# A change to a kernel

A Trainium2 kernel in Tile for eight cores. Each change is traced through the code before it is run; then its result is given, and at the end why.

## The inputs

From the reference program:

~~~python
D_MODEL = 2048
BATCH = 1
SEQ = 256
DEPTH = 1
CHUNK = 64
D_MIX = D_MODEL
D_ATTN = D_MIX // 2
D_POOL = D_MIX - D_ATTN
HEAD_DIM = 128
N_HEADS = D_ATTN // HEAD_DIM
POOL_WINDOWS = (2, 4, 8, 16)
N_POOL_GROUPS = len(POOL_WINDOWS)
POOL_GROUP_DIM = D_POOL // N_POOL_GROUPS
D_FF = ((8 * D_MODEL // 3 + 127) // 128) * 128
Q_BLOCK = 128
N_MOD = 9
D_IN_PROJ = 3 * D_ATTN + N_HEADS + D_POOL
EPS = 1e-6
kernel_name = "hybrid_fox_pool_macaron_block"
_drawn_inputs = setup_float32
def setup_float32(seed: int = 0) -> dict:
    key = jax.random.key(0)
    ks = jax.random.split(key, 20)
    L = DEPTH
    return {
        "x": _nrm(ks[0], (BATCH, SEQ, D_MODEL), 1.0),
        "c": _nrm(ks[1], (BATCH, D_MODEL), 1.0),
        "w_ada": _nrm(ks[2], (L, D_MODEL, N_MOD * D_MODEL), 0.5 * D_MODEL ** -0.5),
        "b_ada": _nrm(ks[3], (L, N_MOD * D_MODEL), 0.02),
        "ffn1_norm_g": 1.0 + _nrm(ks[4], (L, D_MODEL), 0.05),
        "ffn1_w_in": _nrm(ks[5], (L, D_MODEL, 2 * D_FF), D_MODEL ** -0.5),
        "ffn1_w_out": _nrm(ks[6], (L, D_FF, D_MODEL), D_FF ** -0.5),
        "mix_norm_g": 1.0 + _nrm(ks[7], (L, D_MODEL), 0.05),
        "w_in": _nrm(ks[8], (L, D_MODEL, D_IN_PROJ), D_MODEL ** -0.5),
        "b_forget": jax.random.uniform(ks[9], (L, N_HEADS), jnp.float32, 1.0, 4.0),
        "q_norm_g": 1.0 + _nrm(ks[10], (L, HEAD_DIM), 0.05),
        "k_norm_g": 1.0 + _nrm(ks[11], (L, HEAD_DIM), 0.05),
        "pool_w": _nrm(ks[12], (L, N_POOL_GROUPS, POOL_GROUP_DIM, POOL_GROUP_DIM), POOL_GROUP_DIM ** -0.5),
        "pool_scale": 1.0 + _nrm(ks[13], (L, D_POOL), 0.1),
        "w_out": _nrm(ks[14], (L, D_MIX, D_MODEL), D_MIX ** -0.5),
        "ffn2_norm_g": 1.0 + _nrm(ks[15], (L, D_MODEL), 0.05),
        "ffn2_w_in": _nrm(ks[16], (L, D_MODEL, 2 * D_FF), D_MODEL ** -0.5),
        "ffn2_w_out": _nrm(ks[17], (L, D_FF, D_MODEL), D_FF ** -0.5),
        "final_norm_g": 1.0 + _nrm(ks[18], (D_MODEL,), 0.05),
    }
def setup_float32(seed=0):
    import zlib
    import numpy as np
    out = dict(_drawn_inputs(seed))
    spreads = {}
    factors = {'b_ada': 2.884,
     'ffn1_norm_g': 7.48,
     'mix_norm_g': 5.109,
     'q_norm_g': 8.0,
     'k_norm_g': 8.0,
     'pool_scale': 2.864,
     'ffn2_norm_g': 7.303}
    for name, (base, spread) in spreads.items():
        noise = np.random.default_rng([zlib.crc32(name.encode()), seed]).standard_normal(out[name].shape)
        drawn = base * np.exp(spread * noise) if base else spread * noise
        out[name] = __import__('jax').numpy.asarray(drawn.astype(out[name].dtype))
    for name, factor in factors.items():
        out[name] = (out[name] * factor).astype(out[name].dtype)
    return out
def setup_inputs():
    return {k: jnp.asarray(v).astype(jnp.bfloat16) for k, v in setup_float32(0).items()}
~~~

## The kernel

This version passes the check below. Parts that the changes do not touch are left out, as marked.

~~~python
import concourse.bass as bass
from concourse import mybir
BF = mybir.dt.bfloat16
F32 = mybir.dt.float32
I32 = mybir.dt.int32
AF = mybir.ActivationFunctionType
ALU = mybir.AluOpType
AX = mybir.AxisListType
GROUPS = [list(range(8))]
FF = 688
EPS = 1e-6
# ... lines 12 to 18 stand in the diff
        "c": (None, a),
        "w_ada": (None, a, None),
        "ffn1_w_out": (None, a, None),
        "ffn2_w_out": (None, a, None),
        "b_forget": (None, a),
    }
def kernel(tc, ins, outs):
    nc = tc.nc
    out = outs[0]
    V, A, T, P = nc.vector, nc.scalar, nc.tensor, nc.gpsimd
    pid = nc.sync.partition_id()
    grp = pid // 2
    vgrp = nc.vector.partition_id() // 2
    def mm(o, l, r, start, stop):
        return T.matmul(o, l, r, start=start, stop=stop)
    with tc.sbuf_pool(name="const", bufs=1) as cp, tc.sbuf_pool(
        name="wts", bufs=1
    ) as wp, tc.sbuf_pool(name="act", bufs=1) as ap_, tc.psum_pool(
        name="ps", bufs=1
    ) as pp:
        def bank(i, shape=(128, 512), dt=F32, name="bk"):
            return pp.tile(list(shape), dt, name=f"{name}{i}", tag=f"b{i}", bufs=1)
        gath = [
            cp.tile([36, len(g), 512], BF, name=f"gath{i}")
            for i, g in enumerate(AG_GROUPS)
        ]
        rs = [cp.tile([128, 2048], BF, name=f"rs{h}") for h in range(2)]
        hz = [cp.tile([128, 128, 16], BF, name=f"hz{h}") for h in range(2)]
        ofull = [hz[h][:].rearrange("p t k -> p (t k)").rearrange("p (r f) -> p r f", r=8) for h in range(2)]
        shared = [t[:] for t in gath + rs + hz]
        coll = tc.collective(replica_groups=GROUPS, shared_outs=shared, sems=26)
        cc = coll.__enter__()
        nsem = [0]
        def send(dst, src, acquire=None, **pat):
            sem = cc.sems[nsem[0]]
            nsem[0] += 1
            inc = cc.remote_dma_broadcast_einops(dst, src, remote_sem=sem, **pat)
            cc.wait_inc(sem, inc, acquire=[acquire if acquire is not None else dst])
# ... lines 57 to 59 left out
        def wdma(o, i, rate=330.0):
# ... lines 61 to 65 left out
            while j >= 0 and ahead < 2.4:
                ahead += wdmas[j][1]
                j -= 1
            if j >= 0:
                tc.add_manual_dep(
                    d.ins,
                    wdmas[j][0].ins.name,
# ... lines 73 to 79 left out
        xin, zns = [], []
        def load_x(h):
            t = wp.tile([128, 2048], BF, name=f"x{h}", tag="wo", bufs=6)
            zns.append(wp.tile([128, 2048], BF, name=f"zn{h}", tag="wo", bufs=6))
            nc.sync.dma_start(out=t[:], in_=ins["x"][0, h * 128 : h * 128 + 128, :])
            xin.append(t)
        ada_src = ins["w_ada"][0].rearrange("(k p) n -> p k n", p=128)
        ada_w = {}
        def load_ada(c):
            t = wp.tile([128, 2, 2048], BF, name="ada", bufs=3)
            for q in range(4):
                wdma(
                    t[:, :, q * 512 : q * 512 + 512],
                    ada_src[:, :, c * 2048 + q * 512 : c * 2048 + q * 512 + 512],
                )
            ada_w[c] = t
        def load_win(name):
            src = ins[name][0].rearrange("(k p) (two n) -> p k two n", p=128, two=2)
            ts = []
            for k in range(16):
                t = wp.tile([128, 2, FF], BF, name="win", bufs=16)
                for a in range(2):
                    wdma(t[:, a, :], src[:, k, a, bass.ds(pid * FF, FF)])
                ts.append(t)
            return ts
        def load_wo(name):
            src = ins[name][0]
            ts = []
            for o, n in KT:
                t = wp.tile([128, 2048], BF, name="wo", bufs=6)
                for q in range(2):
                    wdma(t[0:n, q * 1024 : q * 1024 + 1024], src[o : o + n, q * 1024 : q * 1024 + 1024])
                ts.append(t)
            return ts
        cv = cp.tile([2, 128], BF, name="cv")
        A.dma_start(out=cv[:], in_=ins["c"][0, :].rearrange("(k p) -> k p", p=128))
# ... lines 116 to 145 stand in the diff
        nc.sync.dma_start(out=bfg[:], in_=ins["b_forget"][0:1, 0:1].to_broadcast([128, 1]))
        gfin = cp.tile([128, 256], BF, name="gfin")
        for b in range(8):
            nc.sync.dma_start(
                out=gfin[b * 16 : b * 16 + 16, :],
                in_=ins["final_norm_g"][b * 256 : b * 256 + 256]
                .unsqueeze(0)
                .to_broadcast([16, 256]),
            )
        vi = cp.tile([128, 128], F32, name="vi")
        P.iota(vi[:], [[1, 128]], base=0, channel_multiplier=-1, allow_small_or_imprecise_dtypes=True)
        ri = cp.tile([36, 1], I32, name="ri")
        P.iota(ri[:], [[0, 1]], base=0, channel_multiplier=1)
        fi = cp.tile([128, 128], F32, name="fi")
        P.iota(fi[:], [[1, 128]], base=1, channel_multiplier=0, allow_small_or_imprecise_dtypes=True)
        vm = cp.tile([128, 128], I32, name="vm")
        P.iota(vm[:], [[1, 128]], base=128, channel_multiplier=-1)
        bi = cp.tile([128, 128], F32, name="bi")
        P.iota(bi[:], [[1, 8], [0, 16]], base=0, channel_multiplier=0, allow_small_or_imprecise_dtypes=True)
        ident = cp.tile([128, 128], BF, name="ident")
        V.tensor_scalar(ident[:], vi[:], 0.0, None, op0=ALU.is_equal)
        rif = cp.tile([36, 1], F32, name="rif")
        V.tensor_scalar(ri[:], ri[:], 3, None, op0=ALU.bitwise_and)
        V.tensor_copy(rif[:], ri[:])
        sel4 = cp.tile([36, 4], BF, name="sel4")
        V.tensor_scalar(sel4[:], fi[0:36, 0:4], -1.0, rif[:, 0:1], op0=ALU.add, op1=ALU.is_equal)
        epsb = cp.tile([128, 1], F32, name="epsb")
        V.memset(epsb[:], EPS)
        def rsqrt(dst, src, n, scale, E=V):
            w = ap_.tile([128, 2, n], F32, name=f"rsq{n}", bufs=4)
            m, t, y = w[:, 0, :], w[:, 1, :], dst
            E.tensor_scalar(m, src, -0.5 * scale, -0.5 * EPS, op0=ALU.mult, op1=ALU.add)
# ... lines 178 to 184 stand in the diff
                    E.scalar_tensor_tensor(y, t, 1.5, y, op0=ALU.add, op1=ALU.mult)
                else:
# ... lines 187 to 231 stand in the diff
                    T.matmul(
                        pa[32 * a : 32 * a + 32, :],
                        cb[:, k, :],
                        ada_w[c][:, k, a * 512 : a * 512 + 512],
                        start=k == 0,
# ... lines 237 to 244 stand in the diff
                    parts[i][0:128:32, 0 : j + 1, :].rearrange("p c f -> p (c f)"),
                    acquire=gath[i][0:32, :, :],
# ... lines 247 to 262 stand in the diff
                if c % 3 == 0:
                    V.tensor_copy(modc[:, c, :], pm[:, j, :])
                elif c % 3 == 1:
                    s = c // 3
                    V.scalar_tensor_tensor(
                        modc[:, c, :], pm[:, j, :], 1.0, gcol[:, s * 16 : s * 16 + 16],
                        op0=ALU.add, op1=ALU.mult,
# ... lines 270 to 278 stand in the diff
                    V.tensor_scalar(
                        h1[h][:, k, :], src, modc[:, 1, k : k + 1], modc[:, 0, k : k + 1],
                        op0=ALU.mult, op1=ALU.add,
                    )
                else:
                    A.activation(
# ... lines 285 to 291 stand in the diff
        def own_x(b):
            px = bank(b, (128, 16, 32), BF, "px")
            for k in range(16):
                T.transpose(px[:, k, :], xo[:, k * 128 : k * 128 + 128], ident[0:32, 0:32])
            V.tensor_copy(x32[:], px[:].rearrange("p k (h t) -> p h t k", h=2))
        def ffn_in(pw, lhs, w, k):
            for (o, n), p in zip(CB, pw):
                mm(p[:, 0 : 2 * n], lhs(k), w[k][:, :, o : o + n], k == 0, k == 15)
        def ffn_act(pw):
            a = ap_.tile([128, FF], BF, name="actv", bufs=2)
            for (o, n), p in zip(CB, pw):
                s = ap_.tile([128, 256], F32, name="silu", bufs=2)
# ... lines 304 to 324 stand in the diff
        def y_tile():
            return ap_.tile([128, 2048], BF, name="y", bufs=2)
        def rs_send(h, y, i):
            c = slice(i * 1024, i * 1024 + 1024)
            send(rs[h][:, c], y[:, c], rearrange="R (S t) f -> S (R t) f", sizes={"t": 16})
        sel16 = cp.tile([128, 16], BF, name="sel16")
# ... lines 331 to 337 stand in the diff
            for k in range(16):
                mm(ps[:, :, k], rs[h][:, k * 128 : k * 128 + 128], sel16[:], True, True)
            V_.tensor_mul(t[:], ps, modc[:, 3 * s + 2, :].unsqueeze(1).to_broadcast([128, 16, 16]))
            V_.tensor_add(x32[:, h], x32[:, h], t[:])
            V_.tensor_mul(q[:], x32[:, h], x32[:, h])
            V_.tensor_reduce(r[:], q[:], axis=AX.X, op=ALU.add)
            return r
        def chain2(h, s, bk, r):
            mm(bk[:, 256:272], ones[:], r[:], True, True)
            rr = ap_.tile([128, 16], F32, name="rr", bufs=2)
            rsqrt(rr[:], bk[:, 256:272], 16, 1.0 / 2048)
            return rr
        def chain3(h, s, rr):
            xs = ap_.tile([128, 16, 16], F32, name="xs", bufs=2)
            hl = ap_.tile([128, 16, 16], BF, name="hl", bufs=2)
            bc = lambda c: modc[:, c, :].unsqueeze(1).to_broadcast([128, 16, 16])
            V.tensor_mul(xs[:], x32[:, h], bc(3 * s + 1))
            V.tensor_mul(xs[:], xs[:], rr[:].unsqueeze(2).to_broadcast([128, 16, 16]))
            V.tensor_add(hl[:], xs[:], bc(3 * s))
            send(
                hz[h][:].rearrange("p t k -> p (t k)").rearrange("p (r f) -> p r f", r=8),
                hl[:].rearrange("p t k -> p (t k)"),
                acquire=hz[h][:],
                repeat="R p f -> S p R f",
            )
        lh1 = [lambda k, h=h: h1[h][:, k, :] for h in range(2)]
        lhh = [lambda k, h=h: hz[h][:, :, k] for h in range(2)]
        wA = [bank(i, name="w") for i in (0, 1, 2)]
        wB = None
# ... lines 367 to 373 stand in the diff
                if wB is None:
                    wB = [bank(i, name="w") for i in (3, 4, 5)]
                ffn_in(wB, lh1[1], win1, kb)
                kb += 1
        aA = ffn_act(wA)
        V.tensor_scalar(vm[:], vm[:], 15, None, op0=ALU.bitwise_and)
        V.tensor_scalar(sel16[:], vm[:, 0:16], 0.0, None, op0=ALU.is_equal)
# ... lines 381 to 391 stand in the diff
            for j in range(4):
# ... lines 393 to 414 stand in the diff
        wdma(wu[:, :, 256:257], msrc[:, :, bass.ds(pid + 3072, 1)])
        qsrc = ins["w_in"][0][:, 0:3072].rearrange("(k p) (three n) -> p k three n", p=128, three=3)
        for k in range(0, 16, 4):
            for i in range(3):
                wdma(wqkv[:, k : k + 4, i, :], qsrc[:, k : k + 4, i, bass.ds(pid * 128, 128)], 180.0)
            wdma(wu[:, k : k + 4, 0:256], msrc[:, k : k + 4, bass.ds(grp * 256 + 3080, 256)])
        wpool = wp.tile([128, 2, 128], BF, name="wpool")
        wdma(
            wpool[:],
            ins["pool_w"][0].rearrange("g (i c) d -> c (g i) d", i=2)[
                :, bass.ds(grp * 2, 2), bass.ds((pid % 2) * 128, 128)
            ],
        )
        wmo = wp.tile([128, 2, 2048], BF, name="wmo", bufs=1)
        for i in range(2):
            for q in range(2):
                wdma(
                    wmo[:, i, q * 1024 : q * 1024 + 1024],
                    ins["w_out"][0, bass.ds(pid * 128 + i * 1024, 128), q * 1024 : q * 1024 + 1024],
                )
        def out_j(y, h, aT, w, j, b):
            o = bank(b, name="o")
            for k in range(6):
                n = KT[k][1]
                mm(o[:], aT[0:n, k, :], w[k][0:n, j * 512 : j * 512 + 512], k == 0, k == 5)
# ... lines 440 to 458 stand in the diff
        cmask = cp.tile([128, 128], BF, name="cmask")
        V.tensor_scalar(cmask[:], vi[:], 0.0, NEG, op0=ALU.is_gt, op1=ALU.mult)
        nb = cp.tile([128, 1], F32, name="nb")
        V.tensor_copy(nb[:], bfg[:])
# ... lines 463 to 472 stand in the diff
        wc = cp.tile([128, 3], F32, name="wc")
        V.tensor_copy(wc[:, 0:1], wt[:, bass.ds(vgrp, 1)])
        V.reciprocal(wc[:, 1:2], wc[:, 0:1])
        V.tensor_scalar(wc[:, 2:3], wc[:, 0:1], -128.0, None, op0=ALU.add)
        band = cp.tile([128, 3, 128], BF, name="band")
        bt = cp.tile([128, 2, 128], F32, name="bt")
        V.tensor_scalar(bt[:, 0, :], vi[:], wc[:, 0:1], None, op0=ALU.is_lt)
        V.scalar_tensor_tensor(bt[:, 0, :], vi[:], 0.0, bt[:, 0, :], op0=ALU.is_ge, op1=ALU.mult)
        V.scalar_tensor_tensor(band[:, 1, :], bt[:, 0, :], wc[:, 1:2], ident[:], op0=ALU.mult, op1=ALU.subtract)
        V.tensor_scalar(bt[:, 1, :], fi[:], wc[:, 0:1], None, op0=ALU.min)
        V.reciprocal(bt[:, 1, :], bt[:, 1, :])
        V.tensor_mul(bt[:, 0, :], bt[:, 0, :], bt[:, 1, :])
        V.tensor_sub(band[:, 0, :], bt[:, 0, :], ident[:])
        V.tensor_scalar(band[:, 2, :], vi[:], wc[:, 2:3], wc[:, 1:2], op0=ALU.is_lt, op1=ALU.mult)
        kT = cp.tile([128, 2, 128], BF, name="kT")
# ... lines 488 to 499 stand in the diff
            z = ap_.tile([128, 4], F32, name="zf", bufs=2)
            for i in range(2):
# ... lines 502 to 508 stand in the diff
            V.tensor_scalar(qk[:, 0, :], pq[:, 0:128], ss[:, 2:3], None, op0=ALU.mult)
            V.tensor_scalar(qk[:, 1, :], pq[:, 128:256], ss[:, 3:4], None, op0=ALU.mult)
            V.scalar_tensor_tensor(z[:, 3:4], z[:, 0:1], 0.0, z[:, 2:3], op0=ALU.max, op1=ALU.add)
            V.tensor_copy(nlf[:, h, 0, :], z[:, 3:4].to_broadcast([128, 128]))
            V.tensor_sub(nlf[:, h, 1, :], z[:, 3:4].to_broadcast([128, 128]), nlf[:, h, 0, :])
            A.activation(uu[:, h, :], pu[:, 0:256], AF.Copy)
            V.tensor_copy(vv[:, h, :], pq[:, 256:384])
            return qk
        def attn2(h, qk, b):
            pt = bank(b, (128, 2, 128), BF, "pqt")
            for i in range(2):
                T.transpose(pt[:, i, :], qk[:, i, :], ident[:])
            qT = ap_.tile([128, 128], BF, name="qT", bufs=2)
            V.tensor_scalar(qT[:], pt[:, 0, :], gq[:, 0:1], None, op0=ALU.mult)
            A.activation(kT[:, h, :], pt[:, 1, :], AF.Copy, scale=gcol[:, 49:50])
            return qT
        def attn3(h, qT, b):
            n = h + 1
            N = 128 * n
            S = bank(b, (128, 256), F32, "S")
            tr2 = tri[:].rearrange("p a b -> p (a b)")
            for lo in range(2):
                mm(S[:, 0:N], nlf[:, 0, lo, :], tr2[:, 0:N], lo == 0, False)
                if h:
                    mm(S[:, 128:256], nlf[:, 1, lo, :], tri[:, 0, :], False, False)
            mm(S[:, N - 128 : N], ident[:], cmask[:], False, False)
# ... lines 535 to 541 stand in the diff
            V.tensor_scalar(pn[:, 0:n, :].rearrange("p a b -> p (a b)"), pr[:, 0:N], st[:, 2:3], None, op0=ALU.mult)
            return pn
        def pool1(h, mixT, b1, b2):
            pp1 = bank(b1, (128, 2, 128), F32, "pp1")
            for i in range(2):
                mm(pp1[:, i, :], uu[:, h, i * 128 : i * 128 + 128], band[:, h, :], True, h == 0)
                if h:
                    mm(pp1[:, i, :], uu[:, 0, i * 128 : i * 128 + 128], band[:, 2, :], False, True)
            pT = ap_.tile([128, 2, 128], BF, name="pT", bufs=2)
            A.activation(pT[:], pp1[:], AF.Copy)
            pp2 = bank(b2, (128, 128), F32, "pp2")
# ... lines 553 to 565 stand in the diff
            V.tensor_copy(mixT[:, 0, :], po[:])
        def mix_out(h, mixT, banks):
            y = y_tile()
            for j in range(4):
# ... lines 570 to 610 stand in the diff
        rg = cp.tile([36, 2], F32, name="rg")
        for hf in range(2):
            V.tensor_scalar(rg[:, hf : hf + 1], rif[:], 2.0, float(hf), op0=ALU.mult, op1=ALU.add)
            V.tensor_scalar(selg[:, hf, :], bi[0:36, :], rg[:, hf : hf + 1], None, op0=ALU.is_equal)
        gate = cp.tile([128, 256], F32, name="gate")
        xf = cp.tile([128, 2, 256], F32, name="xf")
        def to_rows(h, b):
            xc = ap_.tile([128, 2, 8, 16], F32, name="xc", bufs=1)
            V.tensor_copy(xc[:], x32[:, h].rearrange("p t (b j) -> p j b t", j=2))
            pr = bank(b, (128, 256), F32, "rows")
            for j in range(2):
                mm(pr[:, j * 128 : j * 128 + 128], xc[:, j].rearrange("p b t -> p (b t)"), identf[:], True, True)
            V.tensor_copy(xf[:, h, :], pr[:])
        wA = [bank(i, name="w") for i in (0, 1, 2)]
        wB = None
# ... lines 626 to 639 stand in the diff
                    wB = [bank(i, name="w") for i in (3, 4, 5)]
# ... lines 641 to 657 stand in the diff
        def fin_send(h, y):
            send(
                rs[h][:].rearrange("p (r f) -> p r f", r=8), y[:],
                acquire=rs[h][:],
                rearrange="R (S t) (b f) -> S (b t) R f", sizes={"t": 16, "b": 8},
            )
# ... lines 664 to 682 stand in the diff
            V.tensor_add(xf[:, h, :], xf[:, h, :], t[:])
            V.scalar_tensor_tensor(
                junk[:], xf[:, h, :], 1.0, xf[:, h, :], op0=ALU.mult, op1=ALU.mult, accum_out=ss[:, 0:1]
            )
            return bk, ss
        def fin2(h, bk, ss):
            mm(bk[:, 256:257], s2[:], ss[:, 0:1], True, True)
            rsqrt(ss[:, 1:2], bk[:, 256:257], 1, 1.0 / 2048)
            o = ap_.tile([128, 256], BF, name="on", bufs=2)
            V.scalar_tensor_tensor(o[:], xf[:, h, :], ss[:, 1:2], gfin[:], op0=ALU.mult, op1=ALU.mult)
            send(ofull[h], o[:], acquire=hz[h][:], repeat="R (b t) f -> S (R t) b f", sizes={"t": 16})
        def fin3(h):
            for q in range(2):
                c = slice(q * 1024, q * 1024 + 1024)
                (nc.scalar if h and q else nc.sync).dma_start(
                    out=out[0, h * 128 : h * 128 + 128, c],
                    in_=ofull[h][:, q * 4 : q * 4 + 4, :].rearrange("p b f -> p (b f)"),
                )
        out_j(yB, 1, aTB, wo2, 0, 3)
        fA = fin1(0, 6)
        out_j(yB, 1, aTB, wo2, 1, 4)
        out_j(yB, 1, aTB, wo2, 2, 3)
        fin2(0, *fA)
        out_j(yB, 1, aTB, wo2, 3, 4)
        fin_send(1, yB)
        fin3(0)
        fB = fin1(1, 0)
        fin2(1, *fB)
        fin3(1)
        man.__exit__(None, None, None)
        coll.__exit__(None, None, None)
~~~

## The check

Each version is built for the chip and then run in the instruction-level simulator with its race detector on. The run must end, and the outputs must be finite and agree with the reference within bounds. A version can fail by a data race, a semaphore race, a deadlock, NaN or inf, wrong values, a read of memory that it has not written, or a refusal by the build. The simulator fills memory that was never written with NaN and refuses most reads of bytes that still belong to an earlier tile. Tile gives a tile its slot at its first write; tiles of one tag take their slots in the order in which the code first writes them, while other ready work may be reordered; a deadlock over slots is found when the kernel is built. The race detector takes semaphore waits and drains, with what follows from them, as order. Queue order serves between TensorE's matmuls and transposes, except in the row-tile case below; on another engine it does not order a compute instruction's write after an earlier compute instruction's read, whatever the distance. It also counts as data races, when nothing orders them, two engines on one PSUM bank and 32-partition quadrant, reads included; two matmuls from different row tiles of one tiling mode into one bank and quadrant; and two Pool instructions in which different Q7 cores both read or both write the same 16 partitions, the cores being counted from each operand's start partition. A wait on an engine's compute instruction covers its earlier compute instructions. Most reads of SBUF or PSUM bytes last written under another tensor's name are refused, padding included.

## Change 1, to the kernel above

~~~diff
--- before.py
+++ after.py
@@ -12,7 +12,7 @@
 NEG = -1.0e30
 KT = [(0, 128), (128, 128), (256, 128), (384, 128), (512, 128), (640, 48)]
 CB = [(0, 256), (256, 256), (512, 176)]
-AG_GROUPS = [[0, 1], [2], [3, 4], [5], [6, 7], [8]]
+AG_GROUPS = [[0, 1], [2, 3, 4], [5], [6, 7], [8]]
 def input_shard_spec():
     a = ("core_a", "core_b", "hbm")
     return {
@@ -116,30 +116,27 @@
         load_x(0)
         load_ada(0)
         load_ada(1)
-        vecs = cp.tile([52, 128], BF, name="vecs")
+        load_x(1)
+        vecs = cp.tile([51, 128], BF, name="vecs")
         for i, n in enumerate(["ffn1_norm_g", "mix_norm_g", "ffn2_norm_g"]):
-            A.dma_start(
+            nc.sync.dma_start(
                 out=vecs[i * 16 : i * 16 + 16, :],
                 in_=ins[n][0, :].rearrange("(k p) -> k p", p=128),
             )
-        A.dma_start(out=vecs[48:49, :], in_=ins["q_norm_g"][0:1, :])
-        A.dma_start(out=vecs[49:50, :], in_=ins["k_norm_g"][0:1, :])
+        bsrc = ins["b_ada"][0, :].rearrange("(c a f) -> a c f", c=9, a=4)
+        nc.sync.dma_start(out=gath[0][32:36, :, :], in_=bsrc[:, 0:2, :])
+        nc.sync.dma_start(out=vecs[48:49, :], in_=ins["q_norm_g"][0:1, :])
+        nc.sync.dma_start(out=vecs[49:50, :], in_=ins["k_norm_g"][0:1, :])
         nc.sync.dma_start(
             out=vecs[50:51, :], in_=ins["pool_scale"][0:1, bass.ds(pid * 128, 128)]
         )
-        nc.sync.dma_start(
-            out=vecs[51:52, :], in_=ins["pool_scale"][0:1, bass.ds(pid * 128, 128)]
-        )
-        bsrc = ins["b_ada"][0, :].rearrange("(c a f) -> a c f", c=9, a=4)
-        A.dma_start(out=gath[0][32:36, :, :], in_=bsrc[:, 0:2, :])
-        load_x(1)
+        win1 = load_win("ffn1_w_in")
         xo = cp.tile([32, 2048], BF, name="xo")
         for h in range(2):
             nc.sync.dma_start(
                 out=xo[h * 16 : h * 16 + 16, :],
                 in_=ins["x"][0, bass.ds(pid * 16 + h * 128, 16), :],
             )
-        win1 = load_win("ffn1_w_in")
         for i, g in list(enumerate(AG_GROUPS))[1:]:
             nc.sync.dma_start(out=gath[i][32:36, :, :], in_=bsrc[:, g[0] : g[-1] + 1, :])
         bfg = cp.tile([128, 1], BF, name="bfg")
@@ -178,7 +175,7 @@
             E.tensor_scalar(
                 y.bitcast(I32), m.bitcast(I32), -0.5, 519526879.0, op0=ALU.mult, op1=ALU.add
             )
-            for _ in range(3):
+            for _ in range(2):
                 E.tensor_mul(t, y, y)
                 E.tensor_mul(t, t, m)
                 if E is V:
@@ -187,45 +184,47 @@
                     E.tensor_scalar(t, t, 1.5, None, op0=ALU.add)
                     E.tensor_mul(y, y, t)
         zT = [None, None]
+        ssx = cp.tile([128, 2, 4], F32, name="ssx")
         def prep_x(h):
-            ss = ap_.tile([128, 4], F32, name="ssx", bufs=2)
+            ss = ssx[:, h, :]
             zn, x = zns[h], xin[h]
+            A.activation(zn[:, 0:1024], x[:, 0:1024], AF.Square, accum_out=ss[:, 0:1])
+            V.scalar_tensor_tensor(
+                zn[:, 1024:2048], x[:, 1024:2048], 1.0, x[:, 1024:2048],
+                op0=ALU.mult, op1=ALU.mult, accum_out=ss[:, 1:2],
+            )
+            V.tensor_add(ss[:, 2:3], ss[:, 0:1], ss[:, 1:2])
+            rsqrt(ss[:, 3:4], ss[:, 2:3], 1, 1.0 / 2048)
             if h == 0:
-                A.activation(zn[:, 0:1024], x[:, 0:1024], AF.Square, accum_out=ss[:, 0:1])
-                V.scalar_tensor_tensor(
-                    zn[:, 1024:2048], x[:, 1024:2048], 1.0, x[:, 1024:2048],
-                    op0=ALU.mult, op1=ALU.mult, accum_out=ss[:, 1:2],
-                )
-                V.tensor_add(ss[:, 2:3], ss[:, 0:1], ss[:, 1:2])
-                rsqrt(ss[:, 3:4], ss[:, 2:3], 1, 1.0 / 2048)
                 for g in range(2):
                     c = slice(g * 1024, g * 1024 + 1024)
                     V.tensor_scalar(zn[:, c], x[:, c], ss[:, 3:4], None, op0=ALU.mult)
-            else:
-                A.activation(zn[:], x[:], AF.Square, accum_out=ss[:, 2:3])
-                rsqrt(ss[:, 3:4], ss[:, 2:3], 1, 1.0 / 2048, P)
-                for g in range(2):
-                    c = slice(g * 1024, g * 1024 + 1024)
-                    P.tensor_scalar(zn[:, c], x[:, c], ss[:, 3:4], None, op0=ALU.mult)
+        wz = cp.tile([128, 512], BF, name="wz")
+        V.memset(wz[:], 0.5)
+        def warm(n, b):
+            pw = bank(b, name="warm")
+            for _ in range(n):
+                mm(pw[:], ident[:], wz[:], True, True)
         def prep_T(h, banks):
             ts = [bank(b, (128, 8, 128), BF, "zT") for b in banks]
             for k in range(16):
                 T.transpose(ts[k % 2][:, k // 2, :], zns[h][:, k * 128 : k * 128 + 128], ident[:])
             zT[h] = ts
-        prep_x(0)
         pc = bank(5, (128, 2), BF, "pc")
         T.transpose(pc[:], cv[:], ident[0:2, 0:2])
         cact = cp.tile([128, 2], F32, name="cact")
         A.activation(cact[:], pc[:], AF.Silu)
         cb = cp.tile([128, 2, 32], BF, name="cb")
         A.activation(cb[:], cact[:].unsqueeze(2).to_broadcast([128, 2, 32]), AF.Copy)
+        warm(8, 2)
+        prep_x(0)
         prep_T(0, (6, 7))
         parts = {}
         chunk_of = {c: (i, j) for i, g in enumerate(AG_GROUPS) for j, c in enumerate(g)}
         def ada_mm(c, b):
             i, j = chunk_of[c]
             if j == 0:
-                parts[i] = cp.tile([128, 2, 512], BF, name="part", bufs=2)
+                parts[i] = cp.tile([128, 3, 512], BF, name="part", bufs=2)
             pa = bank(b, name="pa")
             for k in range(2):
                 for a in range(4):
@@ -237,8 +236,10 @@
                         stop=k == 1,
                         tile_position=(0, 32 * a),
                     )
-            A.activation(parts[i][:, j, 0:256], pa[:, 0:256], AF.Copy)
-            V.tensor_copy(parts[i][:, j, 256:512], pa[:, 256:512])
+            if c % 2:
+                A.activation(parts[i][:, j, :], pa[:], AF.Copy)
+            else:
+                V.tensor_copy(parts[i][:, j, :], pa[:])
             if j == len(AG_GROUPS[i]) - 1:
                 send(
                     gath[i][0:32, :, :].rearrange("p c f -> p (c f)"),
@@ -247,16 +248,17 @@
                     repeat="R a f -> S (R a) f",
                 )
         ada_mm(0, 0)
+        warm(3, 2)
         ada_mm(1, 1)
-        pv = bank(5, (128, 52), BF, "pv")
-        T.transpose(pv[:], vecs[:], ident[0:52, 0:52])
-        gcol = cp.tile([128, 52], F32, name="gcol")
+        pv = bank(5, (128, 51), BF, "pv")
+        T.transpose(pv[:], vecs[:], ident[0:51, 0:51])
+        gcol = cp.tile([128, 51], F32, name="gcol")
         V.tensor_copy(gcol[:], pv[:])
         prep_x(1)
         modc = cp.tile([128, 9, 16], F32, name="modc")
         def mods(i, b):
             g = AG_GROUPS[i]
-            pm = bank(b, (128, 2, 16), F32, "pm")
+            pm = bank(b, (128, 3, 16), F32, "pm")
             for j, c in enumerate(g):
                 for q in range(4):
                     mm(pm[:, j, q:16:4], gath[i][:, j, q * 128 : q * 128 + 128], sel4[:], True, True)
@@ -270,9 +272,10 @@
                     )
                 else:
                     V.tensor_scalar(modc[:, c, :], pm[:, j, :], 1.0 if c == 5 else 0.5, None, op0=ALU.mult)
+        warm(12, 0)
         mods(0, 2)
         h1 = [hz[h][:].rearrange("p t k -> p (t k)").rearrange("p (k t) -> p k t", k=16) for h in range(2)]
-        def modulate(h):
+        def modulate(h, between=lambda k: None):
             for k in range(16):
                 src = zT[h][k % 2][:, k // 2, :]
                 if k % 2 == 0:
@@ -285,7 +288,12 @@
                         h1[h][:, k, :], src, AF.Identity,
                         scale=modc[:, 1, k : k + 1], bias=modc[:, 0, k : k + 1],
                     )
-        modulate(0)
+                between(k)
+        def z_second(k):
+            if k % 2 and k < 8:
+                c = slice(k // 2 * 512, k // 2 * 512 + 512)
+                A.activation(zns[1][:, c], xin[1][:, c], AF.Copy, scale=ssx[:, 1, 3:4])
+        modulate(0, z_second)
         wo1 = load_wo("ffn1_w_out")
         load_ada(2)
         x32 = cp.tile([128, 2, 16, 16], F32, name="x32")
@@ -304,21 +312,24 @@
                 A.activation(s[:, 0:n], p[:, 0:n], AF.Silu)
                 V.tensor_mul(a[:, o : o + n], s[:, 0:n], p[:, n : 2 * n])
             return a
-        def ffn_T(a, b):
-            pt = bank(b, (128, 6, 128), BF, "pt")
+        def ffn_T1(a, b):
+            pt = bank(b, (128, 3, 128), BF, "pt")
             aT = ap_.tile([128, 6, 128], BF, name="actT", bufs=2)
-            for i, (o, n) in enumerate(KT):
-                T.transpose(pt[0:n, i, :], a[:, o : o + n], ident[:])
-                if i == 1:
-                    A.activation(aT[:, 0:2, :], pt[:, 0:2, :], AF.Copy)
-                if i == 3:
-                    V.tensor_copy(aT[:, 2:4, :], pt[:, 2:4, :])
-            A.activation(aT[:, 4, :], pt[:, 4, :], AF.Copy)
-            V.tensor_copy(aT[0:48, 5, :], pt[0:48, 5, :])
+            for i in range(3):
+                T.transpose(pt[:, i, :], a[:, i * 128 : i * 128 + 128], ident[:])
+            A.activation(aT[:, 0:3, :], pt[:], AF.Copy)
             return aT
-        def evac(y, j, p):
+        def ffn_T2(a, aT, b):
+            pt = bank(b, (128, 3, 128), BF, "pt")
+            for i in range(3, 6):
+                o, n = KT[i]
+                T.transpose(pt[0:n, i - 3, :], a[:, o : o + n], ident[:])
+            V.tensor_copy(aT[:, 3:5, :], pt[:, 0:2, :])
+            V.tensor_copy(aT[0:48, 5, :], pt[0:48, 2, :])
+        def evac(y, how, p, j=None):
+            j = how if j is None else j
             o = y[:, j * 512 : j * 512 + 512]
-            if j % 2:
+            if how % 2:
                 V.tensor_copy(o, p)
             else:
                 A.activation(o, p, AF.Copy)
@@ -331,7 +342,7 @@
         ones = cp.tile([128, 128], F32, name="ones")
         def chain1(h, s, bk):
             V_ = V
-            t = ap_.tile([128, 16, 16], F32, name="t3", bufs=2)
+            t = ap_.tile([128, 16, 16], F32, name="t3", bufs=1)
             q = ap_.tile([128, 16, 16], F32, name="sq", bufs=2)
             r = ap_.tile([128, 16], F32, name="red", bufs=2)
             ps = bk[:, 0:256].rearrange("p (t k) -> p t k", k=16)
@@ -367,7 +378,7 @@
         kb = 0
         for k in range(16):
             ffn_in(wA, lh1[0], win1, k)
-            if k == 2:
+            if k == 5:
                 prep_T(1, (3, 4))
                 modulate(1)
             if k >= 6 and k % 3 != 2:
@@ -381,11 +392,17 @@
         V.memset(ones[:], 1.0)
         s2 = cp.tile([128, 128], F32, name="s2")
         V.tensor_scalar(s2[:], vm[:], 0.0, None, op0=ALU.is_equal)
-        for _ in range(2):
-            ffn_in(wB, lh1[1], win1, kb)
-            kb += 1
-        aTA = ffn_T(aA, 7)
-        own_x(7)
+        def fill1(n):
+            nonlocal kb
+            for _ in range(n):
+                if kb < 16:
+                    ffn_in(wB, lh1[1], win1, kb)
+                    kb += 1
+        fill1(3)
+        aTA = ffn_T1(aA, 7)
+        fill1(1)
+        ffn_T2(aA, aTA, 6)
+        fill1(1)
         oA = [bank(i, name="o") for i in (0, 1, 2, 6)]
         def out_k(o, aT, w, k):
             n = KT[k][1]
@@ -393,22 +410,23 @@
                 mm(o[j][:], aT[0:n, k, :], w[k][0:n, j * 512 : j * 512 + 512], k == 0, k == 5)
         for k in range(6):
             out_k(oA, aTA, wo1, k)
-            if k < 3 and kb < 16:
-                ffn_in(wB, lh1[1], win1, kb)
-                kb += 1
+            if k < 2:
+                fill1(1)
         yA = y_tile()
         for j in range(4):
             evac(yA, j, oA[j][:])
             if j % 2:
                 rs_send(0, yA, j // 2)
-        while kb < 16:
-            ffn_in(wB, lh1[1], win1, kb)
-            kb += 1
+        fill1(16)
         load_ada(3)
         load_ada(4)
+        own_x(7)
         ada_mm(2, 7)
         aB = ffn_act(wB)
-        aTB = ffn_T(aB, 7)
+        ada_mm(3, 6)
+        aTB = ffn_T1(aB, 7)
+        ada_mm(4, 0)
+        ffn_T2(aB, aTB, 6)
         wqkv = wp.tile([128, 16, 3, 128], BF, name="wqkv")
         wu = wp.tile([128, 16, 257], BF, name="wu")
         msrc = ins["w_in"][0].rearrange("(k p) n -> p k n", p=128)
@@ -440,19 +458,16 @@
             evac(y, j, o[:])
         yB = y_tile()
         out_j(yB, 1, aTB, wo1, 0, 3)
+        out_j(yB, 1, aTB, wo1, 1, 4)
         mods(1, 5)
-        ada_mm(3, 7)
         cA = bank(6, name="chain")
         rA = chain1(0, 0, cA)
-        out_j(yB, 1, aTB, wo1, 1, 4)
+        out_j(yB, 1, aTB, wo1, 2, 3)
+        rrA = chain2(0, 0, cA, rA)
         rs_send(1, yB, 0)
-        rrA = chain2(0, 0, cA, rA)
-        out_j(yB, 1, aTB, wo1, 2, 3)
-        ada_mm(4, 7)
+        chain3(0, 1, rrA)
         out_j(yB, 1, aTB, wo1, 3, 4)
         rs_send(1, yB, 1)
-        mods(2, 5)
-        chain3(0, 1, rrA)
         tri = cp.tile([128, 2, 128], BF, name="tri")
         V.tensor_scalar(tri[:, 0, :], vi[:], 0.0, None, op0=ALU.is_ge)
         V.memset(tri[:, 1, :], 1.0)
@@ -463,10 +478,6 @@
         gq = cp.tile([128, 1], F32, name="gq")
         V.tensor_scalar(gq[:], gcol[:, 48:49], 128.0**-0.5, None, op0=ALU.mult)
         load_ada(5)
-        cB = bank(6, name="chain")
-        rB = chain1(1, 0, cB)
-        rrB = chain2(1, 0, cB, rB)
-        chain3(1, 1, rrB)
         wt = cp.tile([128, 4], F32, name="wt")
         for g in range(4):
             V.memset(wt[:, g : g + 1], float(2 << g))
@@ -488,12 +499,12 @@
         vv = cp.tile([128, 2, 128], BF, name="vv")
         uu = cp.tile([128, 2, 256], BF, name="uu")
         nlf = cp.tile([128, 2, 2, 128], BF, name="nlf")
-        def qkvu(h, b0, b1):
-            pq, pu = bank(b0, name="pq"), bank(b1, (128, 257), F32, "pu")
-            for k in range(16):
+        def qkvu_banks(b0, b1):
+            return bank(b0, name="pq"), bank(b1, (128, 257), F32, "pu")
+        def qkvu(h, pq, pu, k0, k1):
+            for k in range(k0, k1):
                 mm(pq[:, 0:384], lhh[h](k), wqkv[:, k, :, :].rearrange("p a f -> p (a f)"), k == 0, k == 15)
                 mm(pu[:], lhh[h](k), wu[:, k, :], k == 0, k == 15)
-            return pq, pu
         def attn1(h, pq, pu):
             ss = ap_.tile([128, 4], F32, name="ssq", bufs=2)
             junk = ap_.tile([128, 2, 128], F32, name="junk", bufs=2)
@@ -502,7 +513,7 @@
                 A.activation(junk[:, i, :], pq[:, i * 128 : i * 128 + 128], AF.Square, accum_out=ss[:, i : i + 1])
             V.tensor_scalar(z[:, 0:1], pu[:, 256:257], nb[:, 0:1], -1.0, op0=ALU.add, op1=ALU.mult)
             V.scalar_tensor_tensor(z[:, 1:2], z[:, 0:1], -1.0, z[:, 0:1], op0=ALU.mult, op1=ALU.max)
-            rsqrt(ss[:, 2:4], ss[:, 0:2], 2, 1.0 / 128, P if h else V)
+            rsqrt(ss[:, 2:4], ss[:, 0:2], 2, 1.0 / 128)
             A.activation(z[:, 2:3], z[:, 1:2], AF.Exp, scale=-1.0)
             A.activation(z[:, 2:3], z[:, 2:3], AF.Ln, bias=1.0)
             qk = ap_.tile([128, 2, 128], BF, name="qk", bufs=2)
@@ -535,7 +546,7 @@
             mm(S[:, 0:N], qT[:], kT[:, 0:n, :].rearrange("p a b -> p (a b)"), False, True)
             st = ap_.tile([128, 4], F32, name="st", bufs=2)
             V.tensor_reduce(st[:, 0:1], S[:, 0:N], axis=AX.X, op=ALU.max, negate=True)
-            pr = ap_.tile([128, 256], F32, name="pr", bufs=2)
+            pr = ap_.tile([128, 256], F32, name="pr", bufs=1)
             A.activation(pr[:, 0:N], S[:, 0:N], AF.Exp, bias=st[:, 0:1], accum_out=st[:, 1:2])
             V.reciprocal(st[:, 2:3], st[:, 1:2])
             pn = ap_.tile([128, 2, 128], BF, name="pn", bufs=2)
@@ -553,13 +564,16 @@
             for i in range(2):
                 mm(pp2[:], wpool[:, i, :], pT[:, i, :], i == 0, i == 1)
             A.activation(mixT[:, 1, :], pp2[:], AF.Copy, scale=gcol[:, 50:51])
-        def attn4(h, pn, mixT, b1, b2):
+        def attn4(h, pn, b1):
             n = h + 1
             ppt = bank(b1, (128, 2, 128), BF, "ppt")
             for i in range(n):
                 T.transpose(ppt[:, i, :], pn[:, i, :], ident[:])
             pnT = ap_.tile([128, 2, 128], BF, name="pnT", bufs=2)
             V.tensor_copy(pnT[:, 0:n, :], ppt[:, 0:n, :])
+            return pnT
+        def attn5(h, pnT, mixT, b2):
+            n = h + 1
             po = bank(b2, (128, 128), F32, "po")
             for i in range(n):
                 mm(po[:], vv[:, i, :], pnT[:, i, :], i == 0, i == n - 1)
@@ -570,41 +584,53 @@
                 o = bank(banks[j % len(banks)], name="o")
                 for k in (1, 0):
                     mm(o[:], mixT[:, k, :], wmo[:, k, j * 512 : j * 512 + 512], k == 1, k == 0)
-                evac(y, j, o[:])
+                evac(y, j if h else 0, o[:], j)
                 if j % 2:
                     rs_send(h, y, j // 2)
         def mix_tile():
             return ap_.tile([128, 2, 128], BF, name="mixT", bufs=2)
-        pqA, puA = qkvu(0, 0, 1)
+        pqA, puA = qkvu_banks(0, 1)
+        qkvu(0, pqA, puA, 0, 6)
+        cB = bank(6, name="chain")
+        rB = chain1(1, 0, cB)
+        qkvu(0, pqA, puA, 6, 10)
+        rrB = chain2(1, 0, cB, rB)
+        chain3(1, 1, rrB)
         load_ada(6)
         load_ada(7)
         win2 = load_win("ffn2_w_in")
-        ada_mm(5, 7)
-        load_ada(8)
-        wo2 = load_wo("ffn2_w_out")
+        qkvu(0, pqA, puA, 10, 16)
         qkA = attn1(0, pqA, puA)
-        pqB, puB = qkvu(1, 2, 3)
+        pqB, puB = qkvu_banks(2, 3)
         qTA = attn2(0, qkA, 4)
         pnA = attn3(0, qTA, 5)
         mA = mix_tile()
         pool1(0, mA, 4, 6)
+        qkvu(1, pqB, puB, 0, 5)
+        ptA = attn4(0, pnA, 4)
+        qkvu(1, pqB, puB, 5, 8)
+        attn5(0, ptA, mA, 6)
+        ada_mm(5, 7)
+        load_ada(8)
+        wo2 = load_wo("ffn2_w_out")
+        qkvu(1, pqB, puB, 8, 16)
         qkB = attn1(1, pqB, puB)
-        attn4(0, pnA, mA, 4, 6)
         mix_out(0, mA, (0, 1, 4, 5))
+        ada_mm(6, 6)
         qTB = attn2(1, qkB, 7)
+        ada_mm(7, 5)
+        mods(2, 0)
         pnB = attn3(1, qTB, 2)
         mB = mix_tile()
         pool1(1, mB, 7, 3)
-        ada_mm(6, 6)
-        ada_mm(7, 6)
-        attn4(1, pnB, mB, 7, 3)
-        mods(3, 6)
-        mix_out(1, mB, (0, 1, 4, 5))
         cA = bank(6, name="chain")
         rA = chain1(0, 1, cA)
-        mods(4, 7)
+        ptB = attn4(1, pnB, 7)
         rrA = chain2(0, 1, cA, rA)
+        mods(3, 2)
+        attn5(1, ptB, mB, 3)
         chain3(0, 2, rrA)
+        mix_out(1, mB, (0, 1, 4, 5))
         identf = cp.tile([128, 128], F32, name="identf")
         V.tensor_scalar(identf[:], vi[:], 0.0, None, op0=ALU.is_equal)
         selg = cp.tile([36, 2, 128], BF, name="selg")
@@ -626,14 +652,15 @@
         kb = 0
         for k in range(16):
             ffn_in(wA, lhh[0], win2, k)
-            if k == 0:
+            if k == 2:
                 cB = bank(6, name="chain")
                 rB = chain1(1, 1, cB)
-            if k == 1:
+            if k == 5:
                 rrB = chain2(1, 1, cB, rB)
                 chain3(1, 2, rrB)
-            if k == 3:
+            if k == 9:
                 to_rows(0, 7)
+            if k == 12:
                 to_rows(1, 7)
             if k >= 6 and k % 3 != 2:
                 if wB is None:
@@ -641,17 +668,23 @@
                 ffn_in(wB, lhh[1], win2, kb)
                 kb += 1
         aA = ffn_act(wA)
-        for _ in range(2):
-            ffn_in(wB, lhh[1], win2, kb)
-            kb += 1
-        aTA = ffn_T(aA, 7)
+        def fill2(n):
+            nonlocal kb
+            for _ in range(n):
+                if kb < 16:
+                    ffn_in(wB, lhh[1], win2, kb)
+                    kb += 1
+        fill2(3)
+        aTA = ffn_T1(aA, 7)
+        fill2(1)
+        ffn_T2(aA, aTA, 6)
+        fill2(1)
         ada_mm(8, 7)
         oA = [bank(i, name="o") for i in (0, 1, 2, 6)]
         for k in range(6):
             out_k(oA, aTA, wo2, k)
-            if k < 3 and kb < 16:
-                ffn_in(wB, lhh[1], win2, kb)
-                kb += 1
+            if k < 2:
+                fill2(1)
         yA = y_tile()
         for j in range(4):
             evac(yA, j, oA[j][:])
@@ -664,19 +697,18 @@
         fin_send(0, yA)
         pg = bank(7, (128, 256), F32, "pg")
         for hf in range(2):
-            mm(pg[:], selg[:, hf, :], gath[5][:, 0, hf * 256 : hf * 256 + 256], hf == 0, hf == 1)
+            mm(pg[:], selg[:, hf, :], gath[4][:, 0, hf * 256 : hf * 256 + 256], hf == 0, hf == 1)
         V.tensor_scalar(gate[:], pg[:], 0.5, None, op0=ALU.mult)
-        while kb < 16:
-            ffn_in(wB, lhh[1], win2, kb)
-            kb += 1
+        fill2(16)
         aB = ffn_act(wB)
-        aTB = ffn_T(aB, 7)
+        aTB = ffn_T1(aB, 7)
+        ffn_T2(aB, aTB, 6)
         yB = y_tile()
         def fin1(h, b):
             bk = bank(b, name="fin")
             for r in range(8):
                 mm(bk[:, 0:256], ident[:], rs[h][:, r * 256 : r * 256 + 256], r == 0, r == 7)
-            t = ap_.tile([128, 256], F32, name="t3", bufs=2)
+            t = ap_.tile([128, 256], F32, name="t3", bufs=1)
             junk = ap_.tile([128, 256], F32, name="junk", bufs=2)
             ss = ap_.tile([128, 2], F32, name="ssf", bufs=2)
             V.tensor_mul(t[:], bk[:, 0:256], gate[:])
~~~

### Trace

1. The hunks in order.
 - `AG_GROUPS` goes from six groups to five; this sets the `gath` tiles, `chunk_of` and the `mods` indices.
 - The early loads move to `nc.sync`. `vecs` shrinks from 52 to 51 rows and the duplicate row 51 goes. `load_win` and `load_x(1)` move up.
 - `rsqrt` runs two Newton passes instead of three.
 - `prep_x`: `ssx` becomes a const tile and half 1 leaves Pool. `wz` and `warm` are new (banks 2 and 0).
 - `part` becomes three wide and its evacuation uses one engine per chunk.
 - `pv` and `gcol` become 51 columns, and the transpose uses `ident[0:51, 0:51]`. `pm` becomes three wide.
 - `modulate` gets a callback, `z_second`.
 - `ffn_T` splits over banks 7 and 6; `evac` gets a second index.
 - `t3` and `pr` drop to one buffer.
 - `fill1` and `fill2` replace the loops. `own_x`, `ada_mm`, `mods`, the chains, `qkvu` and `attn4`/`attn5` are reordered.
 - The gate reads `gath[4]`.

2. Groups. Chunks 0,1 / 2,3,4 / 5 / 6,7 / 8 give indices 0 to 4. `mods(1,5)` follows `ada_mm(4, 0)` and writes `modc` 2, 3 and 4. `chain1(.,0)` reads 2, and `chain3(.,1)` reads 4 and 3. `mods(2,0)` writes 5 before `chain1(0, 1, cA)`, and `mods(3,2)` writes 6 and 7 before `chain3(0, 2, rrA)`. Chunk 8 is `gath[4]`, which the gate reads. One send fewer keeps the count under `sems=26`.

3. Slots of `ada`, three. Loads 0, 1, 2 fill them; 3 and 4 reuse those of 0 and 1, whose `ada_mm` is earlier. Load 5 follows `ada_mm(2)`, loads 6 and 7 follow `ada_mm(3)` and `ada_mm(4)`, and load 8 follows `ada_mm(5,7)`. No load waits on a later reader.

4. Tag `wo`, six slots. First writes come in the order x0, x1, zn0, zn1, then six `wo1` tiles. Two `wo1` tiles take free slots and four wait for x0, x1, zn0 and zn1. The last of these releases at `prep_T(1, (3, 4))`, which needs `z_second` and no `wo1` data. So no cycle arises.

5. `z_second` runs for k = 1, 3, 5, 7: starts 0, 512, 1024, 1536. All 2048 columns are written before `prep_T(1)`. Its scale `ssx[:, 1, 3:4]` comes from `prep_x(1)`, earlier in the code.

6. Two Newton passes. The term -0.5·bits(m) gives 2^30 + 2^22 − bits(x)/2; adding 519526879 gives 1597463007 − bits(x)/2, the usual seed with about 3.4 % error. The passes leave about 0.17 %, then about 5e-6. That is harmless beside bf16.

7. Trips of `kb`. The first loop takes k = 6, 7, 9, 10, 12, 13, 15: seven. Then 3, 1, 1 make 12, two more in `out_k` make 14, and `fill1(16)` stops at 16. Start at 0 and stop at 15 each occur once; the second FFN counts alike. `nonlocal kb` names a variable of `kernel`, so it is legal.

8. Banks. `ffn_T1` takes 7 and `ffn_T2` takes 6, before `oA[3]` takes 6. `ada_mm(3, 6)` follows the evacuation of `oA[3]`, and `ada_mm(4, 0)` that of `oA[0]`. Bank 6 holds `cA` from `chain1` to `chain2` with no other bank-6 tile written between, in each of the three places. `mods(2, 0)` follows `mix_out(0)`, and `mods(3, 2)` follows the softmax read of `S` in bank 2. The warm tiles are never read, so their values do not matter.

9. Do remote writes still meet only finished readers? `chain3(0,2)` writes every `hz[0]`. It follows `rs[0]` from all cores, which follows each core's `mix_out(0)` and so its whole `qkvu(0)`. `mix_out(1)` into `rs[1]` follows receipt of `hz[1]` from all cores, hence their `chain1(1,0)`. Both are covered by the received semaphores.

10. Space. `part` adds 2048 bytes and `wz` 1024; `t3` and `pr` give back 1024 each, a net 1 KiB. The printed tiles give const 54336, weights 122400 and activations 34240, together 210976 bytes. The Trainium skill gives about 208 KiB usable, 212992 bytes. About 2016 bytes remain.

11. The transpose `T.transpose(pv[:], vecs[:], ident[0:51, 0:51])` with `pv = bank(5, (128, 51), BF, "pv")`. Rows 0 to 50 are all written by DMA, and `gcol` is read only up to column 50, so the data are complete. The count, however, is now odd: 51 two-byte elements, 102 bytes. The removed lines loaded `pool_scale` a second time into row 51, whose column of `gcol` nothing reads; their only visible effect was an even 52. The other transposes write runs of 2, 32 or 128.

12. Is an odd run allowed? The Trainium skill's PSUM page states that a PE transpose of 2-byte elements writes two slots as one 4-byte word and that an odd count zeroes the half-word after the last element. Slot 50 is therefore paired with a half-word at bytes 102 to 103, outside the 51-column operand. The numbers in `gcol` would survive, since the spare half-word lies in bank 5's padding. Yet the instruction writes outside its declared access pattern, a form the page excludes from those where elements land as the pattern says. The printed lines do not show whether the builder enforces this; the deliberate pad in the passing version points to a check.

13. Weighing. Groups, slots, banks, remote order and space close. The odd transpose remains, met on every schedule as soon as the instruction is built. The forecast is a refusal of that operand by the build, with a pass possible if the spare half-word is tolerated.

Verdict before the run: the build refuses it (chance of passing: 36 in 100).

### Result

The version passed the check.

## Why change 1 passed

A near version deadlocked:

~~~text
concourse.bass_interp.DeadlockException: Deadlock detected!
Tile px5_609 (needed by I-610, InstMatmult from kernel.py::303) is waiting for a slot of tag 'b5' of pool 'ps' (bufs=1); all of that tag's slots are held by w5_459.
Tile silu_645 (needed by I-646, InstActivation from kernel.py::312) is waiting for a slot of tag 'silu' (without tag= or offset=, a tile's tag is its name) of pool 'act' (bufs=2); all of that tag's slots are held by silu_639, silu_642.
Tile ada_812 (needed by I-813, InstDMACopy from kernel.py::61) is waiting for a slot of tag 'ada' (without tag= or offset=, a tile's tag is its name) of pool 'wts' (bufs=3); all of that tag's slots are held by ada_391, ada_599, ada_604.
[cut]
~~~

From that version to this one:

~~~diff
--- before.py
+++ after.py
@@ -421,5 +421,5 @@
         load_ada(3)
         load_ada(4)
-        own_x(5)
+        own_x(7)
         ada_mm(2, 7)
         aB = ffn_act(wB)
~~~

The riskiest spot is the moved `own_x(7)`. It now stands after `fill1(16)` and before `aB = ffn_act(wB)`, while `wB` still holds banks 3, 4 and 5. Each PSUM tag has `bufs=1`, so the bank argument decides. With 7, the earlier tile of that tag is the `pt` of `aTA = ffn_T1(aA, 7)`. Its reader, the ScalarE copy into `aT[:, 0:3, :]`, waits on nothing that comes later. The `px` tile is then copied into `x32` before `ada_mm(2, 7)` takes the bank.

The near version differs only in `own_x(5)`. Its message says that px5_609 waits for tag `b5`, held by w5_459, the third tile of `wB`. That tile is released only by the third trip of `ffn_act(wB)`. That trip needs silu_645, which waits for silu_639 or silu_642. Those are freed by `V.tensor_mul`, likely stuck behind the `x32` copy of `own_x`, which needs px5. ada_812 (likely `load_ada(5)`) likely waits because `ada_mm(2, 7)` stands behind the transposes on TensorE.

The rule, from the message and the code: a one-slot tag must not be first written ahead of the work that releases its holder when that work needs the new tile or stands behind something that needs it. The deadlock was found at the build, so nothing reached a chip.

The trace in hindsight. Step 12 went wrong: "the deliberate pad in the passing version points to a check". A duplicate row was taken as evidence of a builder rule that nothing printed states. For one unit-step run, the Trainium skill's PSUM page says that an odd count zeroes the half-word after the last element; its warning of other addresses concerns stepped outputs and innermost runs of odd length. Here there is a single run with unit step from an aligned start, so its pairs are aligned words and slots 0 to 50 land correctly. Bytes 102 to 103 lie in a tile padded to one bank, and `V.tensor_copy(gcol[:], pv[:])` reads 51 columns. Steps 11 and 12 had these facts, and they support a pass here. Step 13 rested its forecast of a refusal on that supposed check.

Step 8 went through the banks without `own_x(7)`, whose tile, like that of `ada_mm(2, 7)`, is placed between the filling of `wB` and its release. `wB = [bank(i, name="w") for i in (3, 4, 5)]` and `ffn_act(wB)` below it settle that place. Step 8 also counts three places for the bank-6 chain; the code has four `chain1` calls. All four are clear of other bank-6 tiles up to `chain2`.

To carry over. When a call that takes a one-slot PSUM bank moves between an accumulation and its evacuation, check that its bank is not one the accumulation still holds. An odd two-byte transpose into a single run with unit step from an aligned start should be judged by where its last paired half-word lands and who reads it.
